# A change to a kernel

A Trainium2 kernel in raw Bass for eight cores. Each change is traced through the code before it is run; then its result is given, and at the end why.

## The inputs

From the reference program:

~~~python
D_MODEL = 1024
BATCH = 32
SEQ = 256
DEPTH = 2
DEC_BATCH = 4
DEC_SEQ = 2048
PAST_LEN = 256
GRID_W = 64
HEAD_DIM = 128
N_Q_HEADS = 4
N_KV_HEADS = 2
Q_PER_KV = N_Q_HEADS // N_KV_HEADS
ATTN_WIDTH = N_Q_HEADS * HEAD_DIM
KV_WIDTH = N_KV_HEADS * HEAD_DIM
WINDOW = 128
BLOCK = 128
ATTN_SCALE = HEAD_DIM ** -0.5
ROPE_BASE = 10000.0
NEG_INF = -1e30
RNN_WIDTH = 512
RNN_BLOCKS = 8
RNN_BLOCK_W = RNN_WIDTH // RNN_BLOCKS
CONV_W = 4
CONV_PAD_LEFT = 2
LRU_C = 8.0
AB_IN_WIDTH = ATTN_WIDTH + 2 * KV_WIDTH + 2 * RNN_WIDTH
AB_SPLITS = (ATTN_WIDTH, ATTN_WIDTH + KV_WIDTH, ATTN_WIDTH + 2 * KV_WIDTH, ATTN_WIDTH + 2 * KV_WIDTH + RNN_WIDTH)
AB_MIX_WIDTH = ATTN_WIDTH + RNN_WIDTH
CHUNK = 128
SGU_WIDTH = D_MODEL
SGU_GROUPS = 8
SGU_GROUP_W = SGU_WIDTH // SGU_GROUPS
N_EXPERTS = 16
EXPERT_FF = 2048
EC_FACTOR = 2
N_EVEN = (DEPTH + 1) // 2
N_ODD = DEPTH // 2
ALPHA = (2 * DEPTH) ** 0.25
BETA = (8 * DEPTH) ** -0.25
LN_EPS = 1e-6
def setup_inputs(seed: int = 0) -> dict:
    key = jax.random.key(seed)
    ks = iter(jax.random.split(key, 64))
    f32 = jnp.float32
    def nrm(shape, std):
        return jax.random.normal(next(ks), shape, f32) * std
    def gain(shape):
        return 1.0 + nrm(shape, 0.02)
    a_init = jax.random.uniform(next(ks), (N_EVEN, 2, RNN_WIDTH), f32, minval=0.9, maxval=0.999) ** (1.0 / LRU_C)
    return {
        "x_prompt": nrm((BATCH, SEQ, D_MODEL), 1.0),
        "x_sample": nrm((DEC_BATCH, DEC_SEQ, D_MODEL), 1.0),
        "cache_k": nrm((DEC_BATCH, N_EVEN, PAST_LEN, N_KV_HEADS, HEAD_DIM), 1.0),
        "cache_v": nrm((DEC_BATCH, N_EVEN, PAST_LEN, N_KV_HEADS, HEAD_DIM), 1.0),
        "state_rglru": nrm((DEC_BATCH, N_EVEN, 2, RNN_WIDTH), 0.5),
        "c": nrm((DEC_BATCH, D_MODEL), 1.0),
        "c_ctx": nrm((D_MODEL,), 1.0),
        "mod_w": nrm((DEPTH, D_MODEL, 6 * D_MODEL), 0.5 * D_MODEL ** -0.5),
        "mod_b": nrm((DEPTH, 6 * D_MODEL), 0.02),
        "ln_mix_g": gain((DEPTH, D_MODEL)),
        "ln_mix_b": nrm((DEPTH, D_MODEL), 0.02),
        "ln_ffn_g": gain((DEPTH, D_MODEL)),
        "ln_ffn_b": nrm((DEPTH, D_MODEL), 0.02),
        "ab_in_w": nrm((N_EVEN, D_MODEL, AB_IN_WIDTH), D_MODEL ** -0.5),
        "attn_sink": nrm((N_EVEN, N_Q_HEADS), 0.5),
        "rnn_conv_w": nrm((N_EVEN, CONV_W, RNN_WIDTH), CONV_W ** -0.5),
        "rnn_conv_b": nrm((N_EVEN, RNN_WIDTH), 0.02),
        "lru_wa": nrm((N_EVEN, 2, RNN_BLOCKS, RNN_BLOCK_W, RNN_BLOCK_W), RNN_BLOCK_W ** -0.5),
        "lru_ba": nrm((N_EVEN, 2, RNN_WIDTH), 0.05),
        "lru_wx": nrm((N_EVEN, 2, RNN_BLOCKS, RNN_BLOCK_W, RNN_BLOCK_W), RNN_BLOCK_W ** -0.5),
        "lru_bx": nrm((N_EVEN, 2, RNN_WIDTH), 0.05),
        "lru_lambda": jnp.log(a_init) - jnp.log1p(-a_init),
        "ab_out_w": nrm((N_EVEN, AB_MIX_WIDTH, D_MODEL), BETA * AB_MIX_WIDTH ** -0.5),
        "sgu_in_w": nrm((N_ODD, D_MODEL, 2 * SGU_WIDTH), D_MODEL ** -0.5),
        "sgu_in_b": nrm((N_ODD, 2 * SGU_WIDTH), 0.02),
        "sgu_ln_g": gain((N_ODD, SGU_WIDTH)),
        "sgu_ln_b": nrm((N_ODD, SGU_WIDTH), 0.02),
        "sgu_spatial_w": nrm((N_ODD, SGU_GROUPS, CHUNK, CHUNK), 0.5 * CHUNK ** -0.5),
        "sgu_spatial_b": 1.0 + nrm((N_ODD, SGU_GROUPS, CHUNK), 0.1),
        "sgu_out_w": nrm((N_ODD, SGU_WIDTH, D_MODEL), BETA * SGU_WIDTH ** -0.5),
        "router_w": nrm((DEPTH, D_MODEL, N_EXPERTS), D_MODEL ** -0.5),
        "moe_w1": nrm((DEPTH, N_EXPERTS, D_MODEL, EXPERT_FF), D_MODEL ** -0.5),
        "moe_w3": nrm((DEPTH, N_EXPERTS, D_MODEL, EXPERT_FF), D_MODEL ** -0.5),
        "moe_w2": nrm((DEPTH, N_EXPERTS, EXPERT_FF, D_MODEL), BETA * EXPERT_FF ** -0.5),
    }
~~~

## The kernel

This version passes the check below. Parts that the changes do not touch are left out, as marked.

~~~python
import numpy as np
from contextlib import ExitStack
import concourse.bass as bass
import concourse.mybir as mybir
from concourse.bass_utils import run_bass_kernel_spmd
F32 = mybir.dt.float32
BF16 = mybir.dt.bfloat16
# ... lines 8 to 13 stand in the diff
NT = 16
KC = 8
# ... lines 16 to 19 left out
NE = 16
GRP = 2
NIT = NT * 2
VR = {}
# ... lines 24 to 30 stand in the diff
RR = {}
for _l in range(2):
# ... lines 33 to 39 left out
class Region:
    def __init__(self, nc, base, size):
        self.nc, self.base, self.size, self.top = nc, base, size, 0
    def alloc(self, name, shape, dt):
        off = (self.top + 63) // 64 * 64
        n = int(np.prod(shape[1:]))
        nb = n * (2 if dt == BF16 else 4)
        assert off + nb <= self.size, f"{name}: {off + nb} > {self.size}"
        self.top = off + nb
        t = self.nc.alloc_sbuf_tensor_at(name, [shape[0], n], dt, offset=self.base + off)
        ap = t[:, :]
        if len(shape) == 3:
            ap = ap.rearrange("p (a b) -> p a b", b=shape[2])
        elif len(shape) == 4:
            ap = ap.rearrange("p (a b c) -> p a b c", b=shape[2], c=shape[3])
        return ap
    def sub(self, size):
# ... lines 57 to 60 left out
class Count:
    def __init__(self, sem):
        self.sem, self.n = sem, 0
    def up(self):
        self.n += 1
        return 1
class Piece:
    def __init__(self, src, shape, slot, nth):
        self.src, self.shape, self.slot, self.nth = src, shape, slot, nth
def build_program():
    nc = bass.Bass("TRN2", target_bir_lowering=False)
    def din(name, shape):
        return nc.dram_tensor(name, list(shape), F32, kind="ExternalInput").ap()
    x_in = din("x_in", [T, D])
    vecs = din("vecs", [NV, 128])
    rowsrc = din("rowsrc", [NR, D])
# ... lines 77 to 82 stand in the diff
    ab_out_w = din("ab_out_w", [D, D])
    bd_d = din("bd", [16, 128, 128])
    sgu_in_w = din("sgu_in_w", [D, 2 * D])
# ... lines 86 to 95 left out
    with es:
        base = (int(nc.sbuf_base) + 63) // 64 * 64
        A = Region(nc, base, int(nc.sbuf_usable_end) - base)
        ps = [es.enter_context(nc.psum_tensor(f"ps{i}", [P, 512], F32))[:, :] for i in range(8)]
        def sem(name):
            return es.enter_context(nc.semaphore(name))
        identf = A.alloc('identf', [P, 128], F32)
# ... lines 103 to 110 stand in the diff
        modc = A.alloc('modc', [P, 2, 16], F32)
        esink = A.alloc('esink', [P, 4], F32)
        nsp = A.alloc('nsp', [P, 8], F32)
        rw = A.alloc('rw', [P, 2, 8, 16], BF16)
        R1 = A.sub(NT * D * 4)
        xres = Region(nc, R1.base, R1.size).alloc('xres', [P, NT, D], F32)
# ... lines 117 to 123 left out
        P4 = A.sub((A.size - A.top - 64) // 64 * 64)
        def over(region):
            return Region(nc, region.base + (region.top + 63) // 64 * 64, region.size - (region.top + 63) // 64 * 64)
# ... lines 127 to 133 stand in the diff
        pieces = {}
        held = [0] * 6
        def piece(tag, W2d, c0, ncols, slot):
# ... lines 137 to 211 left out
        vec_ld, rw_ld, const_ok, vec_tr, vec_ok, sc_ok = (sem(n) for n in ('vec_ld', 'rw_ld', 'const_ok', 'vec_tr', 'vec_ok', 'sc_ok'))
# ... lines 213 to 215 left out
        row_add = sem('row_add')
        vst = over(R1).alloc('vst', [NV, 128], F32)
        rows_at = {}
# ... lines 219 to 255 left out
        def dve_row(e, dv, l, i, dst, key, nth, plus1=False):
# ... lines 257 to 317 left out
        ln_var, ln_std, ln_nrm, ln_xn, ln_g, ln_b = (sem(f'ln_{k}') for k in ('var', 'std', 'nrm', 'xn', 'g', 'b'))
        class LN:
            def __init__(self, nth, nth_b=0):
                self.at, self.at_b = NT * nth, NT * nth_b
        def dve_ln(e, dv, L, tc, st, xn, lng):
            s = st[:, 16 * (tc % 2):16 * (tc % 2) + 16]
            e.bn_stats(out=s[:, 0:6], in_=xres[:, tc, 0:512]).then_inc(dv.sem, dv.up())
            e.bn_stats(out=s[:, 6:12], in_=xres[:, tc, 512:1024]).then_inc(dv.sem, dv.up())
            e.wait_ge(dv.sem, dv.n)
            e.bn_aggr(out=s[:, 12:14], in_=s[:, 0:12]).then_inc(ln_var, 1)
            e.wait_ge(ln_std, L.at + tc + 1)
            e.reciprocal(out=s[:, 14:15], in_=s[:, 14:15]).then_inc(dv.sem, dv.up())
            e.wait_ge(dv.sem, dv.n)
            e.tensor_scalar(out=s[:, 15:16], in0=s[:, 12:13], scalar1=s[:, 14:15], scalar2=-1.0, op0=ALU.mult,
                            op1=ALU.mult).then_inc(ln_nrm, 1)
            e.wait_ge(ln_xn, L.at + tc + 1)
            e.tensor_tensor(out=xn, in0=xn, in1=lng, op=ALU.mult).then_inc(ln_g, 1)
        def act_ln(e, L, tc, st, xn, src):
            s = st[:, 16 * (tc % 2):16 * (tc % 2) + 16]
            e.wait_ge(ln_var, L.at + tc + 1)
            e.activation(out=s[:, 14:15], in_=s[:, 13:14], func=AF.Sqrt, bias=LN_EPS, scale=1.0).then_inc(ln_std, 1)
            e.wait_ge(ln_nrm, L.at + tc + 1)
            if tc >= 2:
                e.wait_ge(ln_b, L.at_b + tc - 1)
            e.activation(out=xn, in_=src, func=AF.Identity, bias=s[:, 15:16], scale=s[:, 14:15]).then_inc(ln_xn, 1)
        ep = {}
        for l in range(2):
            ep[l] = {k: sem(f'ep{l}_{k}') for k in ('mm', 'gm', 'sum')}
# ... lines 346 to 362 left out
        def dve_epilogue(e, dv, l, rows):
            q = ep[l]
            for tc in range(NT):
                if l == 0:
                    e.wait_ge(xres_ld[tc % 4], 16 * (tc // 4 + 1))
                for dh in range(2):
                    i = tc * 2 + dh
                    e.wait_ge(q['mm'], i + 1)
                    e.tensor_tensor(out=tmpg[dh], in0=ps[4 + i % 4], in1=rows['g2'][:, dh * 512:(dh + 1) * 512],
                                    op=ALU.mult).then_inc(q['gm'], 1)
                    xs = xres[:, tc, dh * 512:(dh + 1) * 512]
                    e.wait_ge(q['gm'], i + 1)
                    e.scalar_tensor_tensor(out=xs, in0=xs, scalar=ALPHA, in1=tmpg[dh], op0=ALU.mult,
                                           op1=ALU.add).then_inc(q['sum'], 1)
                e.wait_ge(q['sum'], 2 * tc + 2)
                dve_ln(e, dv, q['ln'], tc, stt_, xnb[tc % 2], rows['lng'])
        def pool_epilogue(e, gp, l, rows):
            L = ep[l]['ln']
            for tc in range(NT):
                xn = xnb[tc % 2]
                e.wait_ge(ln_g, L.at + tc + 1)
                e.tensor_tensor(out=xres[:, tc, :], in0=xn, in1=rows['lnb'], op=ALU.add).then_inc(gp.sem, gp.up())
                e.wait_ge(gp.sem, gp.n)
                e.tensor_tensor(out=xn, in0=xres[:, tc, :], in1=rows['s4p'], op=ALU.mult).then_inc(gp.sem, gp.up())
                e.wait_ge(gp.sem, gp.n)
                e.tensor_tensor(out=xm_tok[:, tc, :], in0=xn, in1=rows['s3'], op=ALU.add).then_inc(ln_b, 1)
        m_r = Region(nc, P4.base, P4.size)
# ... lines 390 to 426 stand in the diff
            pe_cols(e, 0)
            e.wait_ge(cols_ok, 1)
# ... lines 429 to 440 left out
            it = 0
# ... lines 442 to 604 left out
            for half in range(2):
                e.drain().then_inc(w_used[wv[half].slot], 1)
            meet(e, 'pe')
            for i in (2, 3, 4):
                pe_row(e, 1, i)
            pe_epilogue(e, 1, [uT[:, kc, :] for kc in range(8)])
# ... lines 611 to 675 stand in the diff
                for fg in range(4):
                    p1, p3, p2 = (pieces[f'{nm}_{l}_{e_}_{fg}'] for nm in ('w1', 'w3', 'w2'))
# ... lines 678 to 689 stand in the diff
                        if fc == 3:
                            mm.then_inc(w_used[p1.slot], 1)
                        if fc == 0:
                            e.wait_ge(*wfull(p3))
# ... lines 694 to 720 stand in the diff
            meet(e, 'pe')
            meet(e, 'pe')
        def act_prog(e):
            ac = Count(sa)
            e.wait_ge(vec_ok, 1)
            e.activation(out=sc, in_=vcol('c', 0, 8), func=AF.Silu).then_inc(sc_ok, 1)
            e.activation(out=esink, in_=vcol('sink', 0, 4), func=AF.Exp).then_inc(ac.sem, ac.up())
            e.activation(out=nsp, in_=vcol('lam', 0, 8), func=AF.Exp, scale=-1.0).then_inc(ac.sem, ac.up())
            e.wait_ge(ac.sem, ac.n)
            e.activation(out=nsp, in_=nsp, func=AF.Ln, bias=1.0).then_inc(ac.sem, ac.up())
# ... lines 731 to 795 left out
            for i in range(32):
                e.wait_ge(u_mm, i + 1)
                e.activation(out=uT[:, i // 4, (i % 4) * 512:(i % 4 + 1) * 512], in_=ps[i % 4], func=AF.Gelu_apprx_tanh,
                             bias=vcol('sgub_u', i // 4)).then_inc(u_ev, 1)
# ... lines 800 to 809 left out
            for tc in range(NT):
                act_ln(e, ep[1]['ln'], tc, stt_, xnb[tc % 2], xres[:, tc, :])
# ... lines 812 to 843 stand in the diff
            e.wait_ge(sc_ok, 1)
            e.tensor_copy(out=scB, in_=sc.unsqueeze(2).to_broadcast([P, 8, 128])).then_inc(dv.sem, dv.up())
            e.wait_ge(sa, 3)
            e.tensor_scalar(out=nsp, in0=nsp, scalar1=-8.0, scalar2=None, op0=ALU.mult).then_inc(dv.sem, dv.up())
# ... lines 848 to 854 left out
            for it in range(24):
                tg, i2 = it % 4, it % 2
                if it >= 2:
                    e.wait_ge(rope_add, it - 1)
                e.wait_ge(qk_mm, 2 * it + 1)
                e.tensor_tensor(out=t1[i2], in0=ps[0], in1=ropeC[:, tg * 512:(tg + 1) * 512], op=ALU.mult).then_inc(rope_mul, 1)
# ... lines 861 to 897 left out
            for c in range(4):
# ... lines 899 to 903 left out
                for i in range(1, 4):
                    ins = e.scalar_tensor_tensor(out=xc, in0=xrp[:, :, i:i + 256], scalar=vcol('convw', i * 4 + c), in1=xc, op0=ALU.mult, op1=ALU.add)
# ... lines 906 to 945 left out
            for tc in range(NT + 1):
# ... lines 947 to 966 left out
                if tc >= 1:
                    tb = tc - 1
                    i2 = tb % 2
                    for hh in range(2):
                        e.wait_ge(sx_mm, 2 * tb + hh + 1)
                        e.tensor_tensor(out=mxs[i2][:, hh * 512:(hh + 1) * 512], in0=ps[2 + hh + 2 * i2], in1=spb[:, hh * 512:(hh + 1) * 512],
                                        op=ALU.add).then_inc(sx_add, 1)
# ... lines 974 to 977 left out
                    e.tensor_tensor(out=ug, in0=ug, in1=mxs[i2].rearrange("p (g q) -> p g q", q=128), op=ALU.mult).then_inc(dv.sem, dv.up())
# ... lines 979 to 985 left out
            dve_epilogue(e, dv, 1, rows1)
# ... lines 987 to 1057 stand in the diff
                    slot = (e_ % GRP) * 4 + fg
                    if grp >= 1:
# ... lines 1060 to 1080 stand in the diff
                    scatter_add(NE // GRP - 1, tc - 1)
            scatter_add(NE // GRP - 1, NT - 1)
# ... lines 1083 to 1095 stand in the diff
                e.dma_start(out=rw[:, l], in_=router_w[l].rearrange("(kc p) n -> p kc n", p=128)).then_inc(rw_ld, 16)
            meet(e, 'pool')
# ... lines 1098 to 1101 left out
            for it in range(24):
                i2, tg = it % 2, it % 4
                dst = qT[:, it // 4, tg * 512:(tg + 1) * 512] if it < 16 else kT[:, it // 4 - 4, tg * 512:(tg + 1) * 512]
                e.wait_ge(rope_mul, 2 * it + 2)
                e.tensor_tensor(out=dst, in0=t1[i2], in1=t2[i2], op=ALU.add).then_inc(rope_add, 1)
# ... lines 1107 to 1115 left out
            for c in range(4):
# ... lines 1117 to 1123 left out
                e.tensor_scalar(out=xc, in0=xrp[:, :, 0:256], scalar1=vcol('convw', c), scalar2=vcol('convb', c), op0=ALU.mult,
                                op1=ALU.add).then_inc(cv_0, 1)
                for dr in range(2):
                    e.wait_ge(gt_ev, 16 * c + 8 * dr + 8)
                    e.tensor_tensor(out=i_t[dr], in0=i_t[dr], in1=xc2, op=ALU.mult).then_inc(r_ix, 1)
                e.wait_ge(r_cp, 2 * c + 2)
                e.tensor_tensor(out=hs[0], in0=hs[0], in1=hs[1], op=ALU.add).then_inc(r_sum, 1)
            meet(e, 'pool')
            issue(e, 'modr0_5_1')
            for k in ('s3', 's4p'):
# ... lines 1134 to 1140 stand in the diff
                i2 = tc % 2
                e.wait_ge(ln_g, sln.at + tc + 1)
# ... lines 1143 to 1146 left out
                e.tensor_tensor(out=vnb[i2], in0=vt[i2], in1=lb, op=ALU.add).then_inc(svn, 1)
            meet(e, 'pool')
# ... lines 1149 to 1170 stand in the diff
            meet(e, 'pool')
        def sp_prog(e):
# ... lines 1173 to 1181 left out
            e.dma_start(out=ropeC, in_=rope_d[:, 0:T]).then_inc(rope_ld, 16)
            e.dma_start(out=ropeS, in_=rope_d[:, T:2 * T]).then_inc(rope_ld, 16)
# ... lines 1184 to 1197 left out
            for tc in range(NT):
                e.dma_start(out=xres[:, tc, :], in_=x_in[tc * 128:(tc + 1) * 128, :]).then_inc(xres_ld[tc % 4], 16)
# ... lines 1200 to 1206 left out
            for nm, key in (('modb1_2', 'g2'), ('modb1_3', 's3'), ('modb1_4', 's4p'), ('ln_mix_g1', 'lng'), ('ln_mix_b1', 'lnb')):
                sp_row(e, nm, key, rows1[key])
# ... lines 1209 to 1222 stand in the diff
        l1 = Region(nc, P4.base, P4.size)
        uT = l1.alloc('uT', [P, 8, T], BF16)
        B2u = Region(nc, B2.base, B2.size)
        vb, lg, lb, spb = (B2u.alloc(f'row1_{n}', [P, D], F32) for n in ('vb', 'lg', 'lb', 'spb'))
# ... lines 1227 to 1258 left out
        for gi, wsrc in enumerate((wa, wx)):
# ... lines 1260 to 1282 left out
    return np.ascontiguousarray(np.concatenate([C, Ss], axis=1).astype(np.float32))
# ... lines 1284 to 1295 left out
def _prep_core(inp, core):
    f = lambda k: np.asarray(inp[k], dtype=np.float32)
    is_s = core < 4
# ... lines 1299 to 1306 left out
    def put(name, arr):
        b, n = VR[name]
        V[b:b + n] = np.asarray(arr, np.float32).reshape(n, 128)
# ... lines 1310 to 1318 left out
    put('lam', f("lru_lambda")[0])
    put('h0', f("state_rglru")[core, 0] if is_s else np.zeros((2, 512), np.float32))
    put('sgub_u', f("sgu_in_b")[0, 0:1024])
# ... lines 1322 to 1330 stand in the diff
    for l in range(2):
        for i in range(2, 6):
# ... lines 1333 to 1358 left out
    for core in range(8):
# ... lines 1360 to 1371 left out
~~~

## The check

Each version is built for the chip and then run in the instruction-level simulator with its race detector on. The run must end, and the outputs must be finite and agree with the reference within bounds. A version can fail by a data race, a semaphore race, a deadlock, NaN or inf, wrong values, a read of memory that it has not written, or a refusal by the build. The simulator fills memory that was never written with NaN and refuses most reads of bytes that still belong to an earlier tile. The race detector takes semaphore waits and drains, with what follows from them, as order. Queue order serves between TensorE's matmuls and transposes, except in the row-tile case below; on another engine it does not order a compute instruction's write after an earlier compute instruction's read, whatever the distance. It also counts as data races, when nothing orders them, two engines on one PSUM bank and 32-partition quadrant, reads included; two matmuls from different row tiles of one tiling mode into one bank and quadrant; and two Pool instructions in which different Q7 cores both read or both write the same 16 partitions, the cores being counted from each operand's start partition. A wait on an engine's compute instruction covers its earlier compute instructions. Most reads of SBUF or PSUM bytes last written under another tensor's name are refused, padding included.

## Change 1, to the kernel above

~~~diff
--- before.py
+++ after.py
@@ -8,6 +8,7 @@
 U32 = mybir.dt.uint32
 AF = mybir.ActivationFunctionType
 ALU = mybir.AluOpType
+AX = mybir.AxisListType
 P = 128
 T = 2048
 D = 1024
@@ -24,7 +25,7 @@
 NV = 0
 for _n, _k in ([('c', 8)] + [(f'modb{l}_{i}', 8) for l in range(2) for i in range(2)]
                + [('convw', 16), ('convb', 4), ('ba', 8), ('bx', 8), ('lam', 8), ('h0', 8), ('sgub_u', 8),
-                  ('flags', 4), ('sink', 4)]):
+                  ('flags', 4), ('sink', 4), ('route', 2)]):
     VR[_n] = (NV, _k)
     NV += _k
 assert NV <= 128
@@ -77,6 +78,7 @@
     kctx_d = din("kctxT", [128, 512])
     vctx_d = din("vctx", [128, 512])
     mask_d = din("maskLR", [128, 16 * 2 * 128])
+    group_d = din("groups", [128, 2 * 128])
     rope_d = din("rope", [128, 2 * T])
     mod_w = din("mod_w", [2, D, 6 * D])
     w_in = din("w_in", [D, 2816])
@@ -103,8 +105,12 @@
         identb = A.alloc('identb', [P, 128], BF16)
         onesb = A.alloc('onesb', [P, 128], BF16)
         onesf = A.alloc('onesf', [P, 128], F32)
-        iota128 = A.alloc('iota128', [P, 128], F32)
-        tcol = A.alloc('tcol', [P, 16], F32)
+        iota128 = A.alloc('iota128', [P, 128], BF16)
+        iota256 = A.alloc('iota256', [P, 256], BF16)
+        ones256 = A.alloc('ones256', [P, 256], BF16)
+        grp_same = A.alloc('grp_same', [P, 128], BF16)
+        grp_before = A.alloc('grp_before', [P, 128], BF16)
+        bits = A.alloc('bits', [P, 45], U32)
         Vc = A.alloc('Vc', [P, NV], F32)
         sc = A.alloc('sc', [P, 8], BF16)
         scB = A.alloc('scB', [P, 8, 128], BF16)
@@ -127,7 +133,8 @@
         def vcol(name, j=0, n=1):
             b = VR[name][0] + j
             return Vc[:, b:b + n]
-        carry, ctxb, fS, fP = (vcol('flags', j) for j in range(4))
+        carry, ctxb = (vcol('flags', j) for j in range(2))
+        kcap, slot0 = vcol('route', 0), vcol('route', 1)
         def wslot(p):
             ap = slots[p.slot][:, 0:p.shape[1] * p.shape[2]]
             return ap.rearrange("p (a b) -> p a b", b=p.shape[2])
@@ -390,37 +397,47 @@
         g5 = m_r.alloc('g5', [P, D], F32)
         flng = m_r.alloc('ffn_lng', [P, D], F32)
         flnb = m_r.alloc('ffn_lnb', [P, D], F32)
+        gT = m_r.alloc('gT', [P, 2, NE], F32)
         idxT = m_r.alloc('idxT', [P, 2, NE], F32)
-        gT = m_r.alloc('gT', [P, 2, NE], F32)
-        idxf = m_r.alloc('idxf', [NE, 256], F32)
+        pos = m_r.alloc('pos', [P, 2, 128], F32)
+        tokv = m_r.alloc('tokv', [P, 2, 128, 5], BF16)
         rt_r, ex_r, fl_r = over(m_r), over(m_r), over(m_r)
         xmT = [rt_r.alloc(f'xmT{i}', [P, 8, 128], BF16) for i in range(2)]
-        aff = rt_r.alloc('aff', [NE, T], F32)
-        wS = rt_r.alloc('wS', [NE, T], F32)
-        wPp = rt_r.alloc('wP', [NE, T], F32)
-        idxS, gS, idxP, gP, gf, offr = (rt_r.alloc(n, [NE, 256], F32) for n in ('idxS', 'gS', 'idxP', 'gP', 'gf', 'offr'))
-        mi = rt_r.alloc('mi', [NE, 8], U32)
+        lgs = rt_r.alloc('lgs', [P, 16, NE], F32)
+        lmax, lsum = (rt_r.alloc(n, [P, 16], F32) for n in ('lmax', 'lsum'))
+        aff = rt_r.alloc('aff', [P, 2, 8, NE], F32)
+        rest = rt_r.alloc('rest', [P, 2, 128], F32)
+        affT = rt_r.alloc('affT', [P, 256], F32)
+        hit = rt_r.alloc('hit', [P, 256], BF16)
+        cand = rt_r.alloc('cand', [P, 4], F32)
+        pick = rt_r.alloc('pick', [P, 4], F32)
+        cnt = rt_r.alloc('cnt', [P, 4], BF16)
+        above, tie, rank, taken, place = (rt_r.alloc(n, [P, 256], F32) for n in ('above', 'tie', 'rank', 'taken', 'place'))
+        few = rt_r.alloc('few', [P, 4], F32)
+        fewb = rt_r.alloc('fewb', [P, 4], BF16)
         yg = [ex_r.alloc(f'yg{i}', [P, GRP, 2, D], BF16) for i in range(2)]
         sel = ex_r.alloc('sel', [P, NT, 256], BF16)
         xgT = [ex_r.alloc(f'xgT{i}', [P, 8, 256], BF16) for i in range(2)]
         hid = [ex_r.alloc(f'hid{i}', [P, 4, 256], BF16) for i in range(2)]
         s1 = [ex_r.alloc(f'silu{i}', [P, 256], F32) for i in range(2)]
         selT = [ex_r.alloc(f'selT{i}', [P, GRP * 2, 128], BF16) for i in range(2)]
-        rhe = ex_r.alloc('rhe', [NE, 256], F32)
         fst = fl_r.alloc('ffn_st', [P, 32], F32)
         fxn = [fl_r.alloc(f'ffn_xn{i}', [P, D], F32) for i in range(2)]
-        MO = []
-        for l in range(2):
-            q = {k: sem(f'm{l}_{k}') for k in ('tr', 'xt', 'lg', 'exp', 'rsum', 'rrec', 'affn', 'wp', 'fin', 'itr',
-                                               'rhe', 'bc', 'selb', 'gat', 'gev', 'hmm', 'silu', 'hid', 'stb', 'smm', 'sadd', 'ymm', 'yev')}
-            q['ln'] = LN(3 * l + 1, 2 * l + 1)
-            MO.append(q)
+        per = {'tr': NT, 'xt': NT, 'lg': NT, 'sub': 1, 'exp': 1, 'affn': 2, 'atr': 2, 'cnt': 45, 'tot': 15, 'tie': 2, 'toff': 1, 'tkn': 1,
+               'soff': 1, 'slot': 1, 'str': 1, 'split': 6, 'gi': NE, 'gie': 2 * NE, 'selb': NT * NE, 'gat': KC * NE, 'gev': KC * NE,
+               'hmm': 16 * NE, 'silu': 16 * NE, 'hid': 16 * NE, 'stb': NT * NE // GRP, 'smm': 2 * NT * NE // GRP,
+               'sadd': 2 * NT * NE // GRP, 'ymm': 3 * NE, 'yev': 4 * NE}
+        msem = {k: sem(f'moe_{k}') for k in per}
+        ffn_ln = [LN(1, 1), LN(4, 3)]
+        def moe_at(l):
+            return lambda k, n: (msem[k], l * per[k] + n)
         def psb(i):
             return ps[i].bitcast(BF16)
         NB = NT // (GRP * 4)
+        NCONST = 6 + 45
         def pe_prog(e):
             e.wait_ge(vec_ld, 16)
-            e.wait_ge(const_ok, 6)
+            e.wait_ge(const_ok, NCONST + 1)
             e.transpose(ps[0][:, 0:NV], vst, identf[0:NV, 0:NV]).then_inc(vec_tr, 1)
             e.wait_ge(sc_ok, 1)
             meet(e, 'pe')
@@ -611,65 +628,73 @@
             meet(e, 'pe')
             pe_moe(e, 1)
         def pe_moe(e, l):
-            q = MO[l]
+            q = moe_at(l)
             pe_row(e, l, 5)
             for tc in range(NT):
-                bt, bl = psb(4 + tc % 2), ps[tc // 4]
+                bt = psb(4 + tc % 2)
                 if tc >= 2:
-                    e.wait_ge(q['xt'], tc - 1)
+                    e.wait_ge(*q('xt', tc - 1))
                 for kc in range(KC):
                     mm = e.transpose(bt[:, kc * 128:(kc + 1) * 128], xm_tok[:, tc, kc * 128:(kc + 1) * 128], identb)
-                mm.then_inc(q['tr'], 1)
-                e.wait_ge(q['xt'], tc + 1)
+                mm.then_inc(msem['tr'], 1)
+                e.wait_ge(*q('xt', tc + 1))
                 if tc == 0:
-                    e.wait_ge(rw_ld, 32)
-                if tc == 4:
-                    e.wait_ge(row_add, rows_at[f'{l}_5'] + 2)
+                    e.wait_ge(rw_ld, 64)
                 for kc in range(KC):
-                    mm = e.matmul(bl[0:NE, (tc % 4) * 128:(tc % 4 + 1) * 128], rw[:, l, kc, :], xmT[tc % 2][:, kc, :],
+                    mm = e.matmul(ps[0][:, tc * NE:(tc + 1) * NE], xmT[tc % 2][:, kc, :], rw[:, l, kc, :],
                                   start=kc == 0, stop=kc == KC - 1)
-                mm.then_inc(q['lg'], 1)
-            for bl in range(4):
-                e.wait_ge(q['exp'], bl + 1)
-                e.matmul(ps[bl][0:NE, :], onesf[0:NE, 0:NE], aff[:, bl * 512:(bl + 1) * 512], start=True, stop=True).then_inc(q['rsum'], 1)
-            e.wait_ge(q['fin'], 2)
-            e.wait_ge(q['rrec'], 4)
-            for jc in range(2):
-                e.transpose(ps[0][:, jc * 16:(jc + 1) * 16], idxf[:, jc * 128:(jc + 1) * 128], identf[0:NE, 0:NE])
-                mm = e.transpose(ps[0][:, 32 + jc * 16:32 + (jc + 1) * 16], gf[:, jc * 128:(jc + 1) * 128], identf[0:NE, 0:NE])
-            mm.then_inc(q['itr'], 1)
+                mm.then_inc(msem['lg'], 1)
+            for h in range(2):
+                e.wait_ge(*q('affn', h + 1))
+                e.transpose(ps[3][:, h * 128:(h + 1) * 128], aff[:, h].rearrange("p s e -> p (s e)"), identf).then_inc(msem['atr'], 1)
+            for it in range(15):
+                e.wait_ge(*q('cnt', 3 * it + 3))
+                e.matmul(ps[6][:, 0:4], grp_same, cnt, start=True, stop=True).then_inc(msem['tot'], 1)
+            e.wait_ge(*q('tie', 2))
+            e.matmul(ps[6][:, 8:9], grp_same, fewb[:, 0:1], start=True, stop=True)
+            e.matmul(ps[6][:, 9:10], grp_before, fewb[:, 1:2], start=True, stop=True).then_inc(msem['toff'], 1)
+            e.wait_ge(*q('tkn', 1))
+            e.matmul(ps[6][:, 16:17], grp_before, fewb[:, 2:3], start=True, stop=True).then_inc(msem['soff'], 1)
+            e.wait_ge(*q('slot', 1))
+            for h in range(2):
+                mm = e.transpose(ps[3][:, 256 + h * 128:256 + (h + 1) * 128], place[:, h * 128:(h + 1) * 128], identf)
+            mm.then_inc(msem['str'], 1)
             meet(e, 'pe')
-            free = {6: (q['itr'], 1), 7: (q['itr'], 1)}
+            free = {6: q('str', 1), 7: q('str', 1)}
             nsc = [0]
             def scatter(grp, tc):
                 i = nsc[0]
                 nsc[0] += 1
-                e.wait_ge(q['stb'], i + 1)
+                e.wait_ge(*q('stb', i + 1))
                 for dh in range(2):
                     e.wait_ge(*free[6 + dh])
                     if tc == 0:
-                        e.wait_ge(q['yev'], 4 * GRP * (grp + 1))
+                        e.wait_ge(*q('yev', 4 * GRP * (grp + 1)))
                     for k in range(GRP * 2):
                         mm = e.matmul(ps[6 + dh], selT[tc % 2][:, k, :], yg[grp % 2][:, k // 2, k % 2, dh * 512:(dh + 1) * 512],
                                       start=k == 0, stop=k == GRP * 2 - 1)
-                    mm.then_inc(q['smm'], 1)
-                    free[6 + dh] = (q['sadd'], 2 * i + dh + 1)
-            def index_row(e_):
-                e.wait_ge(q['rhe'], e_ + 1)
+                    mm.then_inc(msem['smm'], 1)
+                    free[6 + dh] = q('sadd', 2 * i + dh + 1)
+            def slot_values(e_):
                 e.wait_ge(*free[7])
-                e.matmul(ps[7][:, 0:256], onesf[0:NE, :], rhe, start=True, stop=True).then_inc(q['bc'], 1)
-                free[7] = (q['selb'], NT * (e_ + 1))
+                for jc in range(2):
+                    for tc in range(NT):
+                        if jc == 0:
+                            e.wait_ge(*q('selb', NT * e_ + tc + 1))
+                        mm = e.matmul(ps[7][:, jc * 8:jc * 8 + 5], sel[:, tc, jc * 128:(jc + 1) * 128],
+                                      tokv[:, tc % 2, (tc // 2) * NE + e_, :], start=tc == 0, stop=tc == NT - 1)
+                mm.then_inc(msem['gi'], 1)
+                free[7] = q('gie', 2 * (e_ + 1))
             def gather(e_):
                 for dc in range(KC):
                     b = 6 + dc % 2
                     e.wait_ge(*free[b])
                     for tc in range(NT):
-                        if dc == 0:
-                            e.wait_ge(q['selb'], NT * e_ + tc + 1)
                         mm = e.matmul(ps[b][:, 0:256], xm_tok[:, tc, dc * 128:(dc + 1) * 128], sel[:, tc, :], start=tc == 0, stop=tc == NT - 1)
-                    mm.then_inc(q['gat'], 1)
-                    free[b] = (q['gev'], KC * e_ + dc + 1)
-            index_row(0)
+                    mm.then_inc(msem['gat'], 1)
+                    free[b] = q('gev', KC * e_ + dc + 1)
+            e.wait_ge(*q('split', 6))
+            slot_values(0)
             gather(0)
             for e_ in range(NE):
                 grp = e_ // GRP
@@ -678,12 +703,12 @@
                     slot = (e_ % GRP) * 4 + fg
                     e.wait_ge(*wfull(p1))
                     if fg == 0:
-                        e.wait_ge(q['gev'], KC * (e_ + 1))
+                        e.wait_ge(*q('gev', KC * (e_ + 1)))
                     for fc in range(4):
                         i = (4 * e_ + fg) * 4 + fc
                         b = 4 + fc % 2
                         if i >= 2:
-                            e.wait_ge(q['hid'], i - 1)
+                            e.wait_ge(*q('hid', i - 1))
                         for dc in range(KC):
                             mm = e.matmul(ps[b][:, 0:256], wslot(p1)[:, dc, fc * 128:(fc + 1) * 128], xgT[e_ % 2][:, dc, :],
                                           start=dc == 0, stop=dc == KC - 1)
@@ -694,27 +719,26 @@
                         for dc in range(KC):
                             mm = e.matmul(ps[b][:, 256:512], wslot(p3)[:, dc, fc * 128:(fc + 1) * 128], xgT[e_ % 2][:, dc, :],
                                           start=dc == 0, stop=dc == KC - 1)
-                        mm.then_inc(q['hmm'], 1)
+                        mm.then_inc(msem['hmm'], 1)
                     e.wait_ge(*wfull(p2))
                     for jc in range(2):
                         if grp >= 1:
                             scatter(grp - 1, slot * NB + jc)
                         if jc == 0:
-                            e.wait_ge(q['hid'], 4 * (4 * e_ + fg + 1))
+                            e.wait_ge(*q('hid', 4 * (4 * e_ + fg + 1)))
                             if fg == 0 and e_ > 0:
-                                e.wait_ge(q['yev'], 4 * e_)
+                                e.wait_ge(*q('yev', 4 * e_))
                         for dh in range(2):
                             for fc in range(4):
                                 mm = e.matmul(ps[jc * 2 + dh], hid[fg % 2][:, fc, jc * 128:(jc + 1) * 128],
                                               wslot(p2)[:, fc, dh * 512:(dh + 1) * 512],
                                               start=fg == 0 and fc == 0, stop=fg == 3 and fc == 3)
                             if fg == 3 and not (jc == 1 and dh == 1):
-                                mm.then_inc(q['ymm'], 1)
+                                mm.then_inc(msem['ymm'], 1)
                     mm.then_inc(w_used[p2.slot], 1)
                     e.drain().then_inc(w_used[p3.slot], 1)
-                    if e_ + 1 < NE and fg == 1:
-                        index_row(e_ + 1)
                     if e_ + 1 < NE and fg == 2:
+                        slot_values(e_ + 1)
                         gather(e_ + 1)
             for tc in range(NT):
                 scatter(NE // GRP - 1, tc)
@@ -812,32 +836,31 @@
             meet(e, 'act')
             act_moe(e, 1)
         def act_moe(e, l):
-            q = MO[l]
-            for bl in range(4):
-                e.wait_ge(q['lg'], 4 * bl + 4)
-                e.activation(out=aff[:, bl * 512:(bl + 1) * 512], in_=ps[bl][0:NE, :], func=AF.Exp).then_inc(q['exp'], 1)
+            q = moe_at(l)
+            e.wait_ge(*q('sub', 1))
+            e.activation(out=lgs, in_=lgs, func=AF.Exp).then_inc(msem['exp'], 1)
             meet(e, 'act')
             def evict_xg(e_):
                 for dc in range(KC):
-                    e.wait_ge(q['gat'], KC * e_ + dc + 1)
-                    e.activation(out=xgT[e_ % 2][:, dc, :], in_=ps[6 + dc % 2][:, 0:256], func=AF.Copy).then_inc(q['gev'], 1)
+                    e.wait_ge(*q('gat', KC * e_ + dc + 1))
+                    e.activation(out=xgT[e_ % 2][:, dc, :], in_=ps[6 + dc % 2][:, 0:256], func=AF.Copy).then_inc(msem['gev'], 1)
             evict_xg(0)
             for e_ in range(NE):
                 for fg in range(4):
                     for fc in range(4):
-                        e.wait_ge(q['hmm'], (4 * e_ + fg) * 4 + fc + 1)
-                        e.activation(out=s1[fc % 2], in_=ps[4 + fc % 2][:, 0:256], func=AF.Silu).then_inc(q['silu'], 1)
+                        e.wait_ge(*q('hmm', (4 * e_ + fg) * 4 + fc + 1))
+                        e.activation(out=s1[fc % 2], in_=ps[4 + fc % 2][:, 0:256], func=AF.Silu).then_inc(msem['silu'], 1)
                     if e_ + 1 < NE and fg == 2:
                         evict_xg(e_ + 1)
             meet(e, 'act')
             for tc in range(NT):
-                act_ln(e, q['ln'], tc, fst, fxn[tc % 2], xres[:, tc, :])
+                act_ln(e, ffn_ln[l], tc, fst, fxn[tc % 2], xres[:, tc, :])
             meet(e, 'act')
         def dve_prog(e):
             dv = Count(sv)
-            e.wait_ge(const_ok, 5)
+            e.wait_ge(const_ok, NCONST)
             e.tensor_scalar(out=identf, in0=identf, scalar1=0.0, scalar2=None, op0=ALU.is_equal).then_inc(const_ok, 1)
-            e.wait_ge(const_ok, 6)
+            e.wait_ge(const_ok, NCONST + 1)
             e.tensor_copy(out=identb, in_=identf).then_inc(dv.sem, dv.up())
             e.wait_ge(vec_tr, 1)
             e.tensor_copy(out=Vc, in_=ps[0][:, 0:NV]).then_inc(vec_ok, 1)
@@ -987,71 +1010,90 @@
             meet(e, 'dve')
             dve_moe(e, dv, 1)
         def dve_moe(e, dv, l):
-            q = MO[l]
+            q = moe_at(l)
             def step(ins):
                 ins.then_inc(dv.sem, dv.up())
                 e.wait_ge(dv.sem, dv.n)
             dve_row(e, dv, l, 5, g5, 'g5', l + 1)
             for tc in range(NT):
-                e.wait_ge(q['tr'], tc + 1)
+                e.wait_ge(*q('tr', tc + 1))
                 if tc >= 2:
-                    e.wait_ge(q['lg'], tc - 1)
-                e.tensor_copy(out=xmT[tc % 2], in_=psb(4 + tc % 2)[:, 0:1024].rearrange("p (a b) -> p a b", b=128)).then_inc(q['xt'], 1)
-            for bl in range(4):
-                e.wait_ge(q['rsum'], bl + 1)
-                e.reciprocal(out=wS[:, bl * 512:(bl + 1) * 512], in_=ps[bl][0:NE, :]).then_inc(q['rrec'], 1)
-            e.wait_ge(q['rrec'], 4)
-            e.tensor_tensor(out=aff, in0=aff, in1=wS, op=ALU.mult).then_inc(q['affn'], 1)
-            e.wait_ge(q['affn'], 1)
-            step(e.tensor_copy(out=wS, in_=aff))
-            for r in range(32):
-                sl = slice(8 * r, 8 * r + 8)
-                step(e.max(out=gS[:, sl], in_=wS))
-                step(e.max_index(out=mi, in_max=gS[:, sl], in_values=wS))
-                e.tensor_copy(out=idxS[:, sl], in_=mi).then_inc(dv.sem, dv.up())
-                step(e.match_replace(out=wS, in_to_replace=gS[:, sl], in_values=wS, imm_value=0.0))
-            e.wait_ge(q['wp'], 2)
-            for s in range(8):
-                seg = wPp[:, s * 256:(s + 1) * 256]
-                for r in range(4):
-                    sl = slice(32 * s + 8 * r, 32 * s + 8 * r + 8)
-                    step(e.max(out=gP[:, sl], in_=seg))
-                    step(e.max_index(out=mi, in_max=gP[:, sl], in_values=seg))
-                    e.tensor_copy(out=idxP[:, sl], in_=mi).then_inc(dv.sem, dv.up())
-                    step(e.match_replace(out=seg, in_to_replace=gP[:, sl], in_values=seg, imm_value=0.0))
-            step(e.tensor_tensor(out=idxP, in0=idxP, in1=offr, op=ALU.add))
-            e.tensor_scalar(out=idxf, in0=idxS, scalar1=fS[0:NE], scalar2=None, op0=ALU.mult).then_inc(dv.sem, dv.up())
-            step(e.tensor_scalar(out=gf, in0=gS, scalar1=fS[0:NE], scalar2=None, op0=ALU.mult))
-            e.scalar_tensor_tensor(out=idxf, in0=idxP, scalar=fP[0:NE], in1=idxf, op0=ALU.mult, op1=ALU.add).then_inc(q['fin'], 1)
-            e.scalar_tensor_tensor(out=gf, in0=gP, scalar=fP[0:NE], in1=gf, op0=ALU.mult, op1=ALU.add).then_inc(q['fin'], 1)
-            e.wait_ge(q['itr'], 1)
-            e.tensor_copy(out=idxT, in_=ps[0][:, 0:32].rearrange("p (a b) -> p a b", b=16)).then_inc(dv.sem, dv.up())
-            step(e.tensor_copy(out=gT, in_=ps[0][:, 32:64].rearrange("p (a b) -> p a b", b=16)))
+                    e.wait_ge(*q('lg', tc - 1))
+                e.tensor_copy(out=xmT[tc % 2], in_=psb(4 + tc % 2)[:, 0:1024].rearrange("p (a b) -> p a b", b=128)).then_inc(msem['xt'], 1)
+            e.wait_ge(*q('lg', NT))
+            lg_ps = ps[0][:, 0:256].rearrange("p (t e) -> p t e", e=NE)
+            step(e.tensor_reduce(out=lmax, in_=lg_ps, axis=AX.X, op=ALU.max))
+            e.tensor_tensor(out=lgs, in0=lg_ps, in1=lmax.unsqueeze(2).to_broadcast([P, 16, NE]), op=ALU.subtract).then_inc(msem['sub'], 1)
+            e.wait_ge(*q('exp', 1))
+            step(e.tensor_reduce(out=lsum, in_=lgs, axis=AX.X, op=ALU.add))
+            step(e.reciprocal(out=lsum, in_=lsum))
+            for h in range(2):
+                e.tensor_tensor(out=aff[:, h], in0=lgs.rearrange("p (s h) e -> p h s e", h=2)[:, h],
+                                in1=lsum.rearrange("p (s h) -> p h s", h=2)[:, h].unsqueeze(2).to_broadcast([P, 8, NE]),
+                                op=ALU.mult).then_inc(msem['affn'], 1)
+            e.memset(cand, 0.0).then_inc(dv.sem, dv.up())
+            e.memset(cnt, 256.0).then_inc(dv.sem, dv.up())
+            e.wait_ge(*q('atr', 2))
+            step(e.tensor_copy(out=affT, in_=ps[3][:, 0:256]))
+            candu = cand.bitcast(U32)
+            for it in range(15):
+                step(e.tensor_tensor(out=candu[:, 1:4], in0=candu[:, 0:1].to_broadcast([P, 3]), in1=bits[:, 3 * it:3 * it + 3],
+                                     op=ALU.bitwise_or))
+                for j in range(1, 4):
+                    e.tensor_scalar(out=hit, in0=affT, scalar1=cand[:, j:j + 1], scalar2=None, op0=ALU.is_ge, op1=ALU.add,
+                                    accum_out=cnt[:, j:j + 1]).then_inc(msem['cnt'], 1)
+                e.wait_ge(*q('tot', it + 1))
+                step(e.scalar_tensor_tensor(out=pick, in0=ps[6][:, 0:4], scalar=kcap, in1=cand, op0=ALU.is_ge, op1=ALU.mult))
+                step(e.tensor_reduce(out=cand[:, 0:1], in_=pick, axis=AX.X, op=ALU.max))
+            e.tensor_scalar(out=above, in0=affT, scalar1=cand[:, 0:1], scalar2=None, op0=ALU.is_gt, op1=ALU.add,
+                            accum_out=fewb[:, 0:1]).then_inc(msem['tie'], 1)
+            e.tensor_scalar(out=tie, in0=affT, scalar1=cand[:, 0:1], scalar2=None, op0=ALU.is_equal, op1=ALU.add,
+                            accum_out=fewb[:, 1:2]).then_inc(msem['tie'], 1)
+            e.wait_ge(*q('tie', 2))
+            e.tensor_tensor_scan(out=rank, data0=ones256, data1=tie, initial=0.0, op0=ALU.mult, op1=ALU.add).then_inc(dv.sem, dv.up())
+            e.wait_ge(*q('toff', 1))
+            step(e.tensor_copy(out=few[:, 0:2], in_=ps[6][:, 8:10]))
+            step(e.scalar_tensor_tensor(out=few[:, 2:3], in0=kcap, scalar=few[:, 0:1], in1=few[:, 1:2], op0=ALU.subtract, op1=ALU.subtract))
+            step(e.scalar_tensor_tensor(out=rank, in0=rank, scalar=few[:, 2:3], in1=tie, op0=ALU.is_le, op1=ALU.mult))
+            step(e.scalar_tensor_tensor(out=taken, in0=rank, scalar=1.0, in1=above, op0=ALU.mult, op1=ALU.add, accum_out=few[:, 3:4]))
+            e.tensor_copy(out=fewb[:, 2:3], in_=few[:, 3:4]).then_inc(msem['tkn'], 1)
+            step(e.tensor_tensor_scan(out=place, data0=ones256, data1=taken, initial=slot0, op0=ALU.mult, op1=ALU.add))
+            e.wait_ge(*q('soff', 1))
+            e.scalar_tensor_tensor(out=place, in0=place, scalar=ps[6][:, 16:17], in1=taken, op0=ALU.add, op1=ALU.mult).then_inc(msem['slot'], 1)
+            e.wait_ge(*q('str', 1))
+            step(e.tensor_copy(out=pos, in_=ps[3][:, 256:512].rearrange("p (h c) -> p h c", h=2)))
             meet(e, 'dve')
             nb = [0]
             def selT_build(grp, tc):
                 i = nb[0]
                 nb[0] += 1
                 if i >= 2:
-                    e.wait_ge(q['smm'], 2 * i - 2)
+                    e.wait_ge(*q('smm', 2 * i - 2))
+                if tc == 0:
+                    e.wait_ge(*q('gie', 2 * GRP * (grp + 1)))
                 for k in range(GRP * 2):
                     ins = e.tensor_scalar(out=selT[tc % 2][:, k, :], in0=iota128, scalar1=float(128 * tc),
                                           scalar2=idxT[:, k % 2, grp * GRP + k // 2:grp * GRP + k // 2 + 1], op0=ALU.add, op1=ALU.is_equal)
-                ins.then_inc(q['stb'], 1)
+                ins.then_inc(msem['stb'], 1)
             def scatter_add(grp, tc):
                 i = grp * NT + tc
                 for dh in range(2):
                     xs = xres[:, tc, dh * 512:(dh + 1) * 512]
-                    e.wait_ge(q['smm'], 2 * i + dh + 1)
+                    e.wait_ge(*q('smm', 2 * i + dh + 1))
                     e.scalar_tensor_tensor(out=xs, in0=xs, scalar=ALPHA if grp == 0 else 1.0, in1=ps[6 + dh], op0=ALU.mult,
-                                           op1=ALU.add).then_inc(q['sadd'], 1)
+                                           op1=ALU.add).then_inc(msem['sadd'], 1)
             def sel_build(e_):
-                e.tensor_scalar(out=rhe, in0=idxf, scalar1=identf[0:NE, e_:e_ + 1], scalar2=None, op0=ALU.mult).then_inc(q['rhe'], 1)
-                e.wait_ge(q['bc'], e_ + 1)
                 for tc in range(NT):
-                    e.tensor_scalar(out=sel[:, tc, :], in0=ps[7][:, 0:256], scalar1=tcol[:, tc:tc + 1], scalar2=None,
-                                    op0=ALU.is_equal).then_inc(q['selb'], 1)
+                    c = (tc // 2) * NE + e_
+                    e.tensor_scalar(out=sel[:, tc, :], in0=iota256, scalar1=pos[:, tc % 2, c:c + 1], scalar2=None,
+                                    op0=ALU.is_equal).then_inc(msem['selb'], 1)
+            def slot_values(e_):
+                e.wait_ge(*q('gi', e_ + 1))
+                v = ps[7][:, 0:16].rearrange("p (j c) -> p j c", c=8)
+                e.tensor_reduce(out=gT[:, :, e_], in_=v[:, :, 0:3], axis=AX.X, op=ALU.add).then_inc(msem['gie'], 1)
+                e.tensor_reduce(out=idxT[:, :, e_], in_=v[:, :, 3:5], axis=AX.X, op=ALU.add).then_inc(msem['gie'], 1)
             sel_build(0)
+            slot_values(0)
             for e_ in range(NE):
                 grp = e_ // GRP
                 for fg in range(4):
@@ -1060,21 +1102,23 @@
                         for i2 in range(NB):
                             selT_build(grp - 1, slot * NB + i2)
                     for fc in range(4):
-                        e.wait_ge(q['silu'], (4 * e_ + fg) * 4 + fc + 1)
-                        e.tensor_tensor(out=hid[fg % 2][:, fc, :], in0=s1[fc % 2], in1=ps[4 + fc % 2][:, 256:512], op=ALU.mult).then_inc(q['hid'], 1)
+                        e.wait_ge(*q('silu', (4 * e_ + fg) * 4 + fc + 1))
+                        e.tensor_tensor(out=hid[fg % 2][:, fc, :], in0=s1[fc % 2], in1=ps[4 + fc % 2][:, 256:512], op=ALU.mult).then_inc(msem['hid'], 1)
                     for jc in range(2):
                         if grp >= 1:
                             scatter_add(grp - 1, slot * NB + jc)
                     if e_ + 1 < NE and fg == 1:
                         sel_build(e_ + 1)
-                e.wait_ge(q['ymm'], 3 * (e_ + 1))
+                    if e_ + 1 < NE and fg == 2:
+                        slot_values(e_ + 1)
+                e.wait_ge(*q('ymm', 3 * (e_ + 1)))
                 for jc in range(2):
                     for dh in range(2):
                         if jc == 1 and dh == 1:
                             e.wait_ge(*wused(pieces[f'w2_{l}_{e_}_3']))
                         e.scalar_tensor_tensor(out=yg[grp % 2][:, e_ % GRP, jc, dh * 512:(dh + 1) * 512], in0=ps[jc * 2 + dh],
                                                scalar=gT[:, jc, e_:e_ + 1], in1=g5[:, dh * 512:(dh + 1) * 512], op0=ALU.mult,
-                                               op1=ALU.mult).then_inc(q['yev'], 1)
+                                               op1=ALU.mult).then_inc(msem['yev'], 1)
             for tc in range(NT):
                 selT_build(NE // GRP - 1, tc)
                 if tc >= 1:
@@ -1083,13 +1127,19 @@
             meet(e, 'dve')
             e.wait_ge(row_ld['fg'], 16 * (l + 1))
             for tc in range(NT):
-                dve_ln(e, dv, q['ln'], tc, fst, fxn[tc % 2], flng)
+                dve_ln(e, dv, ffn_ln[l], tc, fst, fxn[tc % 2], flng)
             meet(e, 'dve')
         def pool_prog(e):
             gp = Count(sg)
             e.iota(iota128, [[1, 128]], base=0, channel_multiplier=0, allow_small_or_imprecise_dtypes=True).then_inc(const_ok, 1)
             e.iota(identf, [[1, 128]], base=0, channel_multiplier=-1, allow_small_or_imprecise_dtypes=True).then_inc(const_ok, 1)
-            e.iota(tcol, [[128, 16]], base=0, channel_multiplier=1, allow_small_or_imprecise_dtypes=True).then_inc(const_ok, 1)
+            e.iota(iota256, [[1, 256]], base=1, channel_multiplier=0, allow_small_or_imprecise_dtypes=True).then_inc(const_ok, 1)
+            e.memset(ones256, 1.0).then_inc(const_ok, 1)
+            for it in range(15):
+                for j in range(3):
+                    e.memset(bits[:, 3 * it + j:3 * it + j + 1], (j + 1) << (28 - 2 * it)).then_inc(const_ok, 1)
+            e.dma_start(out=grp_same, in_=group_d[:, 0:128]).then_inc(rw_ld, 16)
+            e.dma_start(out=grp_before, in_=group_d[:, 128:256]).then_inc(rw_ld, 16)
             e.memset(onesb, 1.0).then_inc(const_ok, 1)
             e.memset(onesf, 1.0).then_inc(const_ok, 1)
             for l in range(2):
@@ -1134,7 +1184,7 @@
                 e.wait_ge(row_ld[k], 16)
             pool_epilogue(e, gp, 0, rows0)
             meet(e, 'pool')
-            pool_moe(e, 0)
+            pool_moe(e, gp, 0)
             e.dma_start(out=spw, in_=spwT_d[:, :].rearrange("p (g q) -> p g q", q=128)).then_inc(spw_ld, 16)
             issue(e, 'w_v1')
             for tc in range(NT):
@@ -1149,22 +1199,35 @@
             issue(e, 'modr1_5_1')
             pool_epilogue(e, gp, 1, rows1)
             meet(e, 'pool')
-            pool_moe(e, 1)
-        def pool_moe(e, l):
-            q = MO[l]
+            pool_moe(e, gp, 1)
+        def pool_moe(e, gp, l):
+            q = moe_at(l)
             last = order.index(f'w2_{l}_{NE - 1}_3')
             ahead = order.index(f'w1_{l}_0_0') + 5
             issue(e, order[ahead])
-            e.wait_ge(q['affn'], 1)
-            e.tensor_copy(out=wPp, in_=aff).then_inc(q['wp'], 1)
-            e.iota(offr, [[256, 8], [0, 32]], base=0, channel_multiplier=0, allow_small_or_imprecise_dtypes=True).then_inc(q['wp'], 1)
+            e.iota(tokv[:, :, :, 3], [[0, 256]], base=0, channel_multiplier=1, allow_small_or_imprecise_dtypes=True).then_inc(msem['split'], 1)
+            for h in range(2):
+                e.iota(tokv[:, h, :, 4].rearrange("p (s e) -> p s e", e=NE), [[256, 8], [0, NE]], base=128 * h, channel_multiplier=0,
+                       allow_small_or_imprecise_dtypes=True).then_inc(msem['split'], 1)
+            af = aff.rearrange("p h s e -> p h (s e)")
+            for h in range(2):
+                e.wait_ge(*q('affn', h + 1))
+            e.tensor_copy(out=tokv[:, :, :, 0], in_=af).then_inc(msem['split'], 1)
+            e.wait_ge(*q('split', 4))
+            e.tensor_tensor(out=rest, in0=af, in1=tokv[:, :, :, 0], op=ALU.subtract).then_inc(gp.sem, gp.up())
+            e.wait_ge(gp.sem, gp.n)
+            e.tensor_copy(out=tokv[:, :, :, 1], in_=rest).then_inc(msem['split'], 1)
+            e.wait_ge(*q('split', 5))
+            e.tensor_tensor(out=rest, in0=rest, in1=tokv[:, :, :, 1], op=ALU.subtract).then_inc(gp.sem, gp.up())
+            e.wait_ge(gp.sem, gp.n)
+            e.tensor_copy(out=tokv[:, :, :, 2], in_=rest).then_inc(msem['split'], 1)
             meet(e, 'pool')
             issue(e, order[last])
             if l == 0:
                 issue(e, 'modc1_1_1')
             meet(e, 'pool')
             e.wait_ge(row_ld['fb'], 16 * (l + 1))
-            L = q['ln']
+            L = ffn_ln[l]
             for tc in range(NT):
                 e.wait_ge(ln_g, L.at + tc + 1)
                 e.tensor_tensor(out=xres[:, tc, :], in0=fxn[tc % 2], in1=flnb, op=ALU.add).then_inc(ln_b, 1)
@@ -1209,14 +1272,14 @@
             meet(e, 'sp')
             sp_moe(e, 1)
         def sp_moe(e, l):
-            q = MO[l]
+            q = moe_at(l)
             for nm, key, dst in ((f'modb{l}_5', 'g5', g5), (f'ln_ffn_g{l}', 'fg', flng), (f'ln_ffn_b{l}', 'fb', flnb)):
                 sp_row(e, nm, key, dst)
             meet(e, 'sp')
             meet(e, 'sp')
             if l == 1:
                 for tc in range(NT):
-                    e.wait_ge(ln_b, q['ln'].at_b + tc + 1)
+                    e.wait_ge(ln_b, ffn_ln[l].at_b + tc + 1)
                     e.dma_start(out=y_d[tc * 128:(tc + 1) * 128, :], in_=xres[:, tc, :]).then_inc(y_out, 16)
                 e.wait_ge(y_out, 16 * NT)
             meet(e, 'sp')
@@ -1322,9 +1385,11 @@
     fl = np.zeros((4, 128), np.float32)
     fl[0] = 1.0 if is_s else 0.0
     fl[1] = 0.0 if is_s else NEGM
-    fl[2] = 1.0 if is_s else 0.0
-    fl[3] = 0.0 if is_s else 1.0
     put('flags', fl)
+    seg = np.arange(128) // NE
+    put('route', np.stack([np.full(128, 256.0 if is_s else 32.0), np.zeros(128) if is_s else 32.0 * seg]))
+    same = (np.arange(128)[:, None] % NE == np.arange(128)[None, :] % NE) if is_s else np.eye(128, dtype=bool)
+    m["groups"] = np.concatenate([same, same & (seg[:, None] < seg[None, :])], axis=1).astype(np.float32)
     put('sink', np.repeat(f("attn_sink")[0][:, None], 128, axis=1))
     m["vecs"] = V
     Rw = np.zeros((NR, D), np.float32)
~~~

### Trace

1. Hunks in order.
- Constants: `AX`, a `route` pair in `VR`, input `groups`. `iota128` becomes bf16; `iota256`, `ones256`, `grp_same`, `grp_before`, `bits` are new; `tcol` goes.
- MoE buffers: `gT`, `idxT`, `pos`, `tokv` persist; new `rt_r` tensors; `rhe` and `idxf` go.
- Semaphores: per-layer sets become one `msem` set offset by `l*per[k]`; `ffn_ln` replaces `q['ln']`.
- PE: logits token-major in `ps[0]`, transposes in `ps[3]`, count sums in `ps[6]`, `slot_values` in `ps[7]`. The `row_add` wait at tc 4 and `index_row` go.
- ACT: one Exp. DVE: a 15-trip threshold search, ranks and places. Pool: `tokv` fill. Host: `route`, `groups`.

2. Start counts. Pool's `const_ok` increments are iota128, identf, iota256, ones256, 45 memsets, onesb, onesf: 51 = `NCONST`. DVE's identf step makes 52, and PE waits for 52. `rw_ld` gets two group loads and two router loads, 64 in all, and the wait is 64, so all four have landed. The group loads cast fp32 to bf16 from the Pool queue, which the Trainium skill's DMA page requires for a cast. `NV` is 8+32+16+4+8·5+4+4+2 = 110, under 128; `put('route')` supplies two rows.

3. Do the shared semaphores count right over two layers? `cnt` 3·15 = 45; `split` 1+2+1+1+1 = 6; `gie` two per expert; `gat` 8 and `selb` 16 per expert; `hmm` 16; `stb` 16 per group of two experts; `smm` and `sadd` twice that; `ymm` 3; `yev` 4. All equal `per`. LN(1,1) and LN(4,3) are the old 3l+1 and 2l+1 at l = 0 and 1.

4. The removed `row_add` wait protected `ps[1]` onward from the row in `pe_row`, whose banks are left out. Logits now go to `ps[0]` only, which the old code also wrote at tc 0 before that wait. `ps[3]` is first written after `q('affn', h + 1)`, a DVE increment after `dve_row` in DVE's queue. `ps[6]` waits on later DVE work still. The row's reads are covered.

5. Logits: sixteen groups, each `start=kc == 0` in `ps[0]`, columns 16tc to 16tc+15. Each finishes before the next starts, and `first_mm` clears bits, not data, so earlier columns stand. DVE reads after `lg` 16. `lmax` is stepped; the subtract has one PSUM and one SBUF input. ACT's in-place Exp waits for `sub`, and DVE's sum waits for `exp`. Subtracting the maximum leaves softmax unchanged.

6. Search, trip 0: cand[0] = 0, and cand 1..3 get bits 1, 2, 3 << 28, with maximum 0x30000000. `cnt` column 0 is 256. PE waits `cnt` 3 and sums with `grp_same`. DVE waits `tot` 1, forms `(sum >= kcap) * cand`, and takes the max. Trip 7 uses shift 14; trip 14 uses shift 0 and waits `cnt` 45, `tot` 15. Thirty bits reach 0x3fffffff, covering 1.0 with no NaN pattern. Counts up to 256 are exact in bf16. Rewriting `cnt` follows the `tot` wait; rewriting `cand[1:4]` follows the stepped `pick`, which covers the earlier compares.

7. `hit` is written three times per trip with no wait between. Is that a race? Nothing reads `hit`, so there is no write after a read. What remains is write after write on one in-order DVE; the check withholds queue order explicitly only for a write after a read. This does not close firmly; the Trainium skill gives no statement on two such writes. It stays a doubt.

8. Is a bf16 `accum_out` (`cnt`, `fewb[:, 0:1]`) accepted? Values are integers up to 256, so numerically exact, but a builder check on narrow accumulation could object. The code uses fp32 `few[:, 3:4]` and a copy for the `taken` sum. That handling may reflect a restriction on that instruction alone. The printed lines do not settle it.

9. Ranks. `tie` 2 lets PE write `ps[6]` columns 8 and 9; DVE copies after `toff`. `kcap - above - ties before` is compared with the inclusive scan. `rank` from the scan is read only after a later step's `dv` wait. `tkn` releases column 16, and the final `place` waits `soff`, using PSUM only as a pointer scalar. On sample cores `grp_before` has row segment below column segment, so matmul output m sums earlier segments. On prompt cores it is zero and `slot0 = 32*seg`. Places are 1 to 256, with 0 for untaken; `iota256` starts at 1. These agree.

10. `tokv`: column 3 is partition p, column 4 is 256s+128h, at most 1920 = 15·128, exact in bf16. Columns 0 to 2 are a three-way split of `aff`. Pool waits gp after each `rest` write and `split` 5 before overwriting `rest` read by the second copy. Every operand starts at partition 0, so each Q7 core keeps its own partitions. PE waits `split` 6. Its index `(tc // 2) * NE + e_` with half tc%2 matches `pos` and the transposed `aff`.

11. `sel_build(e_+1)` lost its `bc` wait: may it overwrite `sel` while gather(e_) reads it? It runs at fg 1 after waiting `silu` 16e+8; that follows `hmm`, a PE matmul issued after `slot_values(e_)` and gather(e_). A wait covers PE's earlier instructions, so the reads are ordered. PE's `slot_values` waits every `selb`, so gather needs none.

12. `ps[7]`: `slot_values` first waits `str`, later the last `gev` or `sadd`. Its jc 0 group completes before jc 1's start; data columns 0..4 and 8..12 survive, and 5..7 are never read. Gather's dc 1 waits `gie` 2(e+1), so DVE's read never meets a PE write or ACT read there. At fg 2 PE issues scatters, then `slot_values(e_+1)`; DVE finishes `hid` and `scatter_add`, then waits `gi` e+2. No cycle. `gT` is read after `ymm`, which follows PE's `gie` wait; `selT_build` at tc 0 waits `gie` 4(grp+1).

13. Aliasing: `rt_r` and `ex_r` overlap, but `pos` and `tokv` lie below both, and a `meet` separates the phases. The bytes read of overlaid tensors are written before those reads. `m_r` plus `ex_r` grows about 1.5 KB and the constants somewhat; the total cannot be formed because regions are left out.

14. Weighing. No certain fault was found. Doubts: a builder refusal of the bf16 accumulator, then repeated writes of `hit`. The riskiest new access is the unguarded `sel` rewrite, closed by `e.wait_ge(*q('silu', (4 * e_ + fg) * 4 + fc + 1))`. The forecast is a pass.

Verdict before the run: it passes the check (chance of passing: 72 in 100).

### Result

The version failed with a data race.

~~~text
RaceCondition: Single-core race (core 0)
WRITE(hit_132) without proper synchronization with prior op WRITE(hit_132) which is DVE instruction #525, but this WRITE is only synchronized with DVE instructions through #524.
Prior Instruction I-28643 : DVE TensorScalarPtr out=[dt.bfloat16@hit_132_set:[[256, 128], [1, 256]], dt.bfloat16@cnt_135_set+1:[[4, 128], [1, 1]]] in=[dt.float32@affT_131_set:[[256, 128], [1, 256]], dt.float32@cand_133_set+1:[[4, 128], [1, 1]]] op0=AluOpType.is_ge reverse0=False op1=AluOpType.add reverse1=False apply_transpose=False is_tensor_scalar_addr=False is_scalar_tensor_tensor=False is_tensor_tensor_scan=False negate_second_output=False  update:S[moe_cnt]++1
Current Instruction I-28644 : DVE TensorScalarPtr out=[dt.bfloat16@hit_132_set:[[256, 128], [1, 256]], dt.bfloat16@cnt_135_set+2:[[4, 128], [1, 1]]] in=[dt.float32@affT_131_set:[[256, 128], [1, 256]], dt.float32@cand_133_set+2:[[4, 128], [1, 1]]] op0=AluOpType.is_ge reverse0=False op1=AluOpType.add reverse1=False apply_transpose=False is_tensor_scalar_addr=False is_scalar_tensor_tensor=False is_tensor_tensor_scan=False negate_second_output=False  update:S[moe_cnt]++1
~~~

## Trying a fix

Step 7 raised this doubt. I-28643 is DVE #525, the `j` = 1 compare writing `cnt` column 1. I-28644 is `j` = 2, ordered only through #524. Both write `hit_132`, so the change's three-compare loop must wait on `moe_cnt` between compares.

~~~diff
--- before.py
+++ after.py
@@ -1043,4 +1043,5 @@
                     e.tensor_scalar(out=hit, in0=affT, scalar1=cand[:, j:j + 1], scalar2=None, op0=ALU.is_ge, op1=ALU.add,
                                     accum_out=cnt[:, j:j + 1]).then_inc(msem['cnt'], 1)
+                    e.wait_ge(*q('cnt', 3 * it + j))
                 e.wait_ge(*q('tot', it + 1))
                 step(e.scalar_tensor_tensor(out=pick, in0=ps[6][:, 0:4], scalar=kcap, in1=cand, op0=ALU.is_ge, op1=ALU.mult))
~~~

Each compare's own increment is now awaited before the next write of `hit`. The values are 1 to 45, offset by 45 in layer 1, and only DVE raises the count, so no wait can block. No memory is added. `above` and `tie` have separate outputs, and the two scans are stepped. The remaining risk is a second fault later in routing or in the expert loop, which this early stop hid. Chance of passing: 80 in 100.

The patched version passed the check.

The run confirms that ordering the writes of `hit` is enough for the check; the patched version was not run on a chip. The patch cures the race and gives up issuing the compares unwaited. The wait at `j` = 3 is spare beside `tot`. "must wait" is too strong: disjoint outputs would also serve. "the two scans are stepped" is false: the `rank` scan has only `.then_inc`, and the next `step` covers it.

## Why change 1 failed

The rule that decides the case comes from the check: waits and drains count as order, and queue order serves only between TensorE instructions, so two writes of the same bytes on DVE race even when nobody reads them. Before the change, each round of the search put its `e.max`, `e.max_index` and `match_replace` in `step`, which waits on `dv.sem`, so no DVE output was rewritten without a wait.

The values in `hit` are never read; the search uses `cnt`, whose columns were already distinct. The printed code therefore gives no path from this overlap to an output on a chip: only the checker objects to this pair. A chip run of the failing version: not run.

The trace in hindsight. Step 7 found the pair and left it as a doubt; step 14 then forecast a pass. Step 7 leaned on "one in-order DVE" because the check names only a write after an earlier read. That narrow wording left write after write open in step 7, and step 14 passed over it, although the check accepts "semaphore waits and drains, with what follows from them, as order" and grants queue order only between TensorE instructions. The first DVE wait after the compares stands behind the `j` loop, so the verdict was within reach.

The VectorE page of the Trainium skill says that the DRAIN does not make a same-engine read after a write safe. That is another pair of accesses, but it gave no ground for taking queue order as enough.

Step 14 called the `sel` rewrite the riskiest new access; that rewrite is unchanged in the patched version, which passed. It listed a refusal of the bf16 accumulator as the first doubt. The build ran, and the patched version keeps `cnt` in BF16 as `accum_out`, so that doubt was unfounded for this builder.

To carry over. When a change has an engine other than TensorE write the same bytes twice, as with a discarded `out` beside `accum_out` in a loop, check that the bytes differ or that a semaphore wait or a drain orders the writes; under this check neither queue order nor the absence of a reader is enough.
